# A change to a kernel

A Trainium2 kernel in Tile. Each change is traced through the code before it is run; then its result is given, and at the end why.

## The inputs

From the reference program:

~~~python
D_MODEL = 1024
BATCH = 1
SEQ = 512
DEPTH = 1
D_CONV = D_MODEL
CONV_WIDTH = 3
MLA_HEADS = 8
QK_NOPE = 128
QK_ROPE = 64
V_HEAD = 128
Q_LORA = 256
KV_LORA = 128
ROPE_THETA = 10000.0
Q_BLOCK = 128
MEM_LEN = 256
MEM_HEADS = 4
MEM_HEAD_DIM = D_MODEL // MEM_HEADS
N_EXPERTS = 16
EXPERT_FF = 1024
CAPACITY_FACTOR = 2
EPS = 1e-6
IN_COLS = 3 * D_CONV + Q_LORA + KV_LORA + QK_ROPE + 2 * D_MODEL
kernel_name = "hybrid_conv_mla_ec_moe_encoder"
_drawn_inputs = setup_inputs
def setup_inputs(seed: int = 0) -> dict:
    key = jax.random.key(seed)
    ks = jax.random.split(key, 32)
    def w(k, shape, fan_in):
        return jax.random.normal(k, shape, jnp.float32) * fan_in ** -0.5
    def g(k, shape):
        return 1.0 + 0.02 * jax.random.normal(k, shape, jnp.float32)
    def bias(k, shape):
        return 0.02 * jax.random.normal(k, shape, jnp.float32)
    L = DEPTH
    return {
        "x": jax.random.normal(ks[0], (BATCH, SEQ, D_MODEL), jnp.float32),
        "mem": jax.random.normal(ks[1], (BATCH, MEM_LEN, D_MODEL), jnp.float32),
        "norm_mix_g": g(ks[2], (L, D_MODEL)),
        "w_in": w(ks[3], (L, D_MODEL, IN_COLS), D_MODEL),
        "conv_w": w(ks[4], (L, CONV_WIDTH, D_CONV), CONV_WIDTH),
        "conv_b": bias(ks[5], (L, D_CONV)),
        "w_conv_out": w(ks[6], (L, D_CONV, D_MODEL), D_CONV),
        "q_norm_g": g(ks[7], (L, Q_LORA)),
        "w_uq": w(ks[8], (L, Q_LORA, MLA_HEADS * (QK_NOPE + QK_ROPE)), Q_LORA),
        "kv_norm_g": g(ks[9], (L, KV_LORA)),
        "w_ukv": w(ks[10], (L, KV_LORA, MLA_HEADS * (QK_NOPE + V_HEAD)), KV_LORA),
        "w_mla_out": w(ks[11], (L, MLA_HEADS * V_HEAD, D_MODEL), MLA_HEADS * V_HEAD),
        "b_gate": bias(ks[12], (L, 2 * D_MODEL)),
        "w_mix_out": w(ks[13], (L, D_MODEL, D_MODEL), D_MODEL),
        "norm_mem_g": g(ks[14], (L, D_MODEL)),
        "norm_memkv_g": g(ks[15], (L, D_MODEL)),
        "w_mem_q": w(ks[16], (L, D_MODEL, MEM_HEADS * MEM_HEAD_DIM), D_MODEL),
        "w_mem_kv": w(ks[17], (L, D_MODEL, 2 * MEM_HEADS * MEM_HEAD_DIM), D_MODEL),
        "w_mem_out": w(ks[18], (L, MEM_HEADS * MEM_HEAD_DIM, D_MODEL), MEM_HEADS * MEM_HEAD_DIM),
        "norm_moe_g": g(ks[19], (L, D_MODEL)),
        "w_router": w(ks[20], (L, D_MODEL, N_EXPERTS), D_MODEL),
        "w_exp_gate": w(ks[21], (L, N_EXPERTS, D_MODEL, EXPERT_FF), D_MODEL),
        "w_exp_up": w(ks[22], (L, N_EXPERTS, D_MODEL, EXPERT_FF), D_MODEL),
        "w_exp_down": w(ks[23], (L, N_EXPERTS, EXPERT_FF, D_MODEL), EXPERT_FF),
        "norm_final_g": g(ks[24], (D_MODEL,)),
    }
def setup_inputs(seed=0):
    import zlib
    import numpy as np
    out = dict(_drawn_inputs(seed))
    spreads = {}
    factors = {'conv_b': 4.179,
     'q_norm_g': 8.0,
     'kv_norm_g': 8.0,
     'b_gate': 8.0,
     'norm_mem_g': 8.0,
     'norm_memkv_g': 8.0,
     'norm_moe_g': 4.159,
     'norm_final_g': 2.852}
    for name, (base, spread) in spreads.items():
        noise = np.random.default_rng([zlib.crc32(name.encode()), seed]).standard_normal(out[name].shape)
        drawn = base * np.exp(spread * noise) if base else spread * noise
        out[name] = __import__('jax').numpy.asarray(drawn.astype(out[name].dtype))
    for name, factor in factors.items():
        out[name] = (out[name] * factor).astype(out[name].dtype)
    return out
~~~

## The kernel

This version passes the check below. Parts that the changes do not touch are left out, as marked.

~~~python
import numpy as np
from collections import deque
from contextlib import ExitStack
from itertools import chain
import concourse.bass as bass
import concourse.tile as tile
from concourse import mybir
from concourse._compat import with_exitstack
FT = mybir.dt.float32
FR = mybir.dt.float32r
IT = mybir.dt.int32
AF = mybir.ActivationFunctionType
OP = mybir.AluOpType
AX = mybir.AxisListType
T, D = 512, 1024
KT = 8
NT = 4
H, DN, DR, DV = 8, 128, 64, 128
QL, KL = 256, 128
M, MH = 256, 4
E, F, C = 16, 1024, 64
EPS = 1e-6
SLOT = 2048
NSLOT = 22
SPLIT_AHEAD = 2
MEM_RESERVE, RES_MM, RES_X = 4, 0, 2
MO0, MOP = 25, 4
LAG, PJ = 3, 5
GA, GB = 2, 2
WARM3, WARM, WARM2, TOP0, EV1, EV2, EV3 = 1, 4, 2, 1, 1, 2, 1
S_GMIX, S_CW, S_CB, S_QG, S_KVG, S_BG = 0, 8, 32, 40, 42, 43
S_GMEM, S_GMKV, S_GMOE, S_GFIN, S_WR = 59, 67, 75, 83, 91
S_ID = S_WR + KT * E
S_SEL = S_ID + 128
S_IOTA = S_SEL + E
S_N = S_TRI = S_IOTA + C
ENTRIES = ([("cq", 0), ("cq", 1), ("ckv", 0), ("kr", 0)]
           + [(n, i) for i in range(KT) for n in ("xc", "gc", "gb")]
           + [(n, i) for i in range(KT) for n in ("gcv", "co")]
           + [("gml", i) for i in range(KT)]
           + [("uk", 0), ("uv", 0)] + [("uq", i) for i in range(H // 2)]
           + [("mo", i) for i in range(KT)]
           + [("mix", i) for i in range(KT)]
           + [("mk", i) for i in range(KT)]
           + [("mv", i) for i in range(KT)]
           + [("mq", i) for i in range(KT)]
           + [("mm", i) for i in range(KT)])
ENTRY_INDEX = {e: i for i, e in enumerate(ENTRIES)}
NCHUNK = (len(ENTRIES) + 1) // 2
PAIR_CHUNKS = 24
NXCHUNK = E // 2 * PAIR_CHUNKS
SPARE = KT - 1
@with_exitstack
def layer_kernel(ctx: ExitStack, tc: tile.TileContext, x, mem, small, rope, dense, experts, out):
    nc = tc.nc
    V, A, PE = nc.vector, nc.scalar, nc.tensor
    cst = ctx.enter_context(tc.tile_pool(name="cst", bufs=1))
    scrp = ctx.enter_context(tc.tile_pool(name="scr", bufs=8))
    minip = ctx.enter_context(tc.tile_pool(name="mini", bufs=3))
    slotp = ctx.enter_context(tc.tile_pool(name="slots", bufs=1))
    psp = ctx.enter_context(tc.tile_pool(name="ps", bufs=1, space=bass.MemoryType.PSUM))
    ctx.enter_context(tc.manual_schedule())
    uid = [0]
    def nm(s):
        uid[0] += 1
        return f"{s}_{uid[0]}"
    free_slots, free_banks = deque(range(NSLOT)), deque(range(8))
    class Slot:
        def __init__(self, dt, name):
            assert free_slots, f"no slot for {name}"
            self.i = free_slots.popleft()
            self.t = slotp.tile([128, SLOT], dt, name=nm(name), tag=f"slot{self.i}")
        def v(self, pat, **kw):
            return self.t.rearrange("p (" + pat + ") -> p " + pat, **kw)
        def free(self):
            free_slots.append(self.i)
    class Bank:
        def __init__(self, name="bank"):
            assert free_banks, "no bank"
            self.i = free_banks.popleft()
            self.t = psp.tile([128, 512], FT, name=nm(name), tag=f"bank{self.i}")
        def free(self):
            free_banks.append(self.i)
    def scr(dt=FT, name="scr"):
        return scrp.tile([128, 512], dt, name=nm(name), tag="scr")
    def mini(dt, name):
        return minip.tile([128, 1024], dt, name=nm(name), tag="mini")
    def cs(shape, dt=FT, name="c"):
        return cst.tile(shape, dt, name=nm(name))
    def f32(ap):
        return ap.bitcast(FT)
    def split(src, hi, lo):
        A.copy(hi, src)
        V.tensor_tensor(lo, src, f32(hi), op=OP.subtract)
    def split_scaled(src, by, hi, lo):
        A.activation(hi, src, AF.Copy, scale=by)
        V.scalar_tensor_tensor(lo, src, by, f32(hi), op0=OP.mult, op1=OP.subtract)
    raw, ent = {}, {}
    st = {"chunk": 0, "split": 0, "xchunk": 0}
    xraw = deque()
    def load_dense(upto):
        while st["chunk"] < min(upto, NCHUNK):
            s = Slot(FT, "raw")
            nc.sync.dma_start(s.t, dense[st["chunk"]])
            raw[st["chunk"]] = s
            st["chunk"] += 1
    def prep_steps(upto, ahead, pieces):
        upto = min(upto, len(ENTRIES))
        load_dense((upto + 1) // 2 + ahead)
        while st["split"] < upto:
            i = st["split"]
            r = raw[i // 2]
            src = r.t[:, (i % 2) * 1024:(i % 2 + 1) * 1024]
            s = Slot(FR, "ent")
            v = s.v("s c", s=2)
            w = 1024 // pieces
            for c in range(0, 1024, w):
                split(src[:, c:c + w], v[:, 0, c:c + w], v[:, 1, c:c + w])
                yield
            ent[i] = s
            st["split"] += 1
            if i % 2 == 1 or i == len(ENTRIES) - 1:
                raw.pop(i // 2).free()
    def prep(upto, ahead=2, pieces=1):
        for _ in prep_steps(upto, ahead, pieces):
            pass
    def load_experts(reserve):
        while st["xchunk"] < NXCHUNK and len(free_slots) > reserve:
            i = st["xchunk"]
            if i == SPARE:
                xraw.append(None)
                st["xchunk"] += 1
                continue
            s = Slot(FT, "xw")
            if i < NXCHUNK - 2:
                nc.sync.dma_start(s.t, experts[i])
            elif i == NXCHUNK - 1:
                for c in range(0, SLOT, 1024):
                    for j, t in ((i - 1, xraw[-1]), (i, s)):
                        nc.sync.dma_start(t.t[:, c:c + 1024], experts[j][:, c:c + 1024])
            xraw.append(s)
            st["xchunk"] += 1
    def load_spare():
        xraw[SPARE] = [scr(name="xs") for _ in range(4)]
        for j, t in enumerate(xraw[SPARE]):
            nc.sync.dma_start(t, experts[SPARE][:, j * 512:(j + 1) * 512])
    class Entry:
        def __init__(self, name, i, ahead=SPLIT_AHEAD):
            self.i = ENTRY_INDEX[(name, i)]
            prep(self.i + 1 + ahead)
            self.s = ent.pop(self.i)
            v = self.s.v("s c", s=2)
            self.hi, self.lo = v[:, 0], v[:, 1]
        def free(self):
            self.s.free()
    class Mac:
        def __init__(self, o, n):
            self.o, self.n, self.k = o, n, 0
        def one(self, lhsT, rhs):
            PE.matmul(self.o, lhsT, rhs, start=self.k == 0, stop=self.k == self.n - 1)
            self.k += 1
        def three(self, l, r):
            self.one(l[0], r[0])
            self.one(l[0], r[1])
            self.one(l[1], r[0])
    class Proj:
        def __init__(self, name, i, act, n=512, ahead=SPLIT_AHEAD):
            self.e, self.act, self.n = Entry(name, i, ahead), act, n
            self.b = Bank(name)
            self.m = Mac(self.b.t[:, 0:n], 3 * KT)
        def run(self, k0, k1):
            for k in range(k0, k1):
                w = slice(k * 128, k * 128 + 128)
                self.m.three((self.e.hi[:, w], self.e.lo[:, w]), self.act[k])
            if k1 == KT:
                self.e.free()
            return self.b
    def proj(name, i, act, n=512):
        return Proj(name, i, act, n).run(0, KT)
    def some(g, n):
        for _ in range(n):
            next(g, None)
    def tiny(n=1, name="tiny"):
        return cst.tile([128, n], FT, name=nm(name), tag=f"tiny{n}", bufs=8)
    def col(o):
        return sm[:, o:o + 1]
    xv = x.rearrange("(a p) d -> p a d", p=128)
    xs = [Slot(FT, "x") for _ in range(2)]
    xt = [xs[a // 2].v("a d", a=2)[:, a % 2] for a in range(NT)]
    nc.sync.dma_start(xt[0], xv[:, 0])
    sm = cs([128, S_N], name="small")
    ident = sm[:, S_ID:S_ID + 128]
    nc.sync.dma_start(ident, small[:, S_ID:S_ID + 128])
    for a in range(1, NT):
        nc.sync.dma_start(xt[a], xv[:, a])
    nc.sync.dma_start(sm[:, 0:S_ID], small[:, 0:S_ID])
    raw[0] = Slot(FT, "raw")
    for h in range(2):
        nc.sync.dma_start(raw[0].t[:, h * 1024:(h + 1) * 1024], dense[0][:, h * 1024:(h + 1) * 1024])
    st["chunk"] = 1
    nc.sync.dma_start(sm[:, S_SEL:S_N], small[:, S_SEL:S_N])
    load_dense(3)
    eps = cs([128, 1], name="eps")
    V.memset(eps, EPS)
    table = cs([128, 1], name="table")
    def load_table(func):
        A.activation(table, eps, func)
    load_table(AF.Sqrt)
    one = cs([128, 1], name="one")
    V.memset(one, 1.0)
    ones = one.to_broadcast([128, 128])
    ones_r = cs([128, 1], FR, name="one_r")
    V.tensor_copy(ones_r, one)
    ones_r = ones_r.to_broadcast([128, 128])
    def keep_warm(b, n):
        for _ in range(n):
            PE.matmul(b.t, ones, one.to_broadcast([128, 512]), start=True, stop=True)
    pads = []
    for i in range(2):
        p = mini(FT, "pad")
        V.memset(p[:, 0:1], 0.0)
        V.memset(p[:, T + 1:T + 2], 0.0)
        pads.append(p)
    def rstd_parts(ss, width, n=1):
        m, r, t = tiny(n), tiny(n), tiny(n)
        A.activation(r, ss, AF.Sqrt, bias=eps, scale=1.0 / width)
        V.tensor_scalar(m, ss, 1.0 / width, EPS, op0=OP.mult, op1=OP.add)
        V.reciprocal(r, r)
        if n == 1:
            V.tensor_scalar(t, m, r, r, op0=OP.mult, op1=OP.mult)
        else:
            V.tensor_tensor(t, m, r, op=OP.mult)
            V.tensor_tensor(t, t, r, op=OP.mult)
        V.tensor_scalar(t, t, -0.5, 1.5, op0=OP.mult, op1=OP.add)
        return r, t
    def rstd(ss, width, n=1, out=None):
        r, t = rstd_parts(ss, width, n)
        out = tiny(n) if out is None else out
        V.tensor_tensor(out, r, t, op=OP.mult)
        return out
    def sq_act(src, acc):
        A.activation(scr(name="junk"), src, AF.Square, accum_out=acc)
    def sq_dve(src, acc):
        V.scalar_tensor_tensor(scr(name="junk"), src, 1.0, src, op0=OP.mult, op1=OP.mult, accum_out=acc)
    def evac_scaled(src, gj, hi, lo):
        A.activation(hi, src, AF.Identity, scale=gj)
        V.scalar_tensor_tensor(lo, src, gj, f32(hi), op0=OP.mult, op1=OP.subtract)
    def transpose_scaled(rows, g, dst):
        w = len(rows) * 128
        m = 512 // w
        for j0 in range(0, KT, m):
            b = Bank("tr")
            for j in range(j0, j0 + m):
                for a, r in enumerate(rows):
                    o = (j - j0) * w + a * 128
                    PE.transpose(b.t[:, o:o + 128], r[:, j * 128:(j + 1) * 128], ident)
            for j in range(j0, j0 + m):
                evac_scaled(b.t[:, (j - j0) * w:(j - j0 + 1) * w], col(g + j), *dst[j])
            b.free()
            yield
    def act_slots(n, name):
        ss = [Slot(FR, name) for _ in range(n // 2)]
        vs = [s.v("k s t", k=2, s=2) for s in ss]
        return ss, [(vs[k // 2][:, k % 2, 0], vs[k // 2][:, k % 2, 1]) for k in range(n)]
    hs = [Slot(FT, "hs") for _ in range(2)]
    ht = [hs[a // 2].v("a d", a=2)[:, a % 2] for a in range(NT)]
    tb = [Bank("tr") for _ in range(KT)]
    keep_warm(tb[0], 4)
    for a in range(NT):
        sa = tiny()
        A.activation(ht[a], xt[a], AF.Square, accum_out=sa)
        r, t = rstd_parts(sa, D)
        for n in range(1 if a < NT - 1 else 2):
            c = slice(n * 512, n * 512 + 512) if a == NT - 1 else slice(0, D)
            V.tensor_scalar(ht[a][:, c], xt[a][:, c], r, t, op0=OP.mult, op1=OP.mult)
        for j in range(KT):
            PE.transpose(tb[j].t[:, a * 128:(a + 1) * 128], ht[a][:, j * 128:(j + 1) * 128], ident)
    h_slots, hT = act_slots(KT, "hT")
    prep(1, pieces=2)
    for j in range(KT):
        evac_scaled(tb[j].t, col(S_GMIX + j), *hT[j])
        tb[j].free()
        if j == PJ:
            prep(2)
    for s in hs + xs:
        s.free()
    lat = Slot(FR, "lat")
    lv = lat.v("k s t", k=2, s=2)
    cqT = [(lv[:, k, 0], lv[:, k, 1]) for k in range(2)]
    lat2 = Slot(FR, "lat2")
    l2 = lat2.v("k s t", k=2, s=2)
    ckvT, krT = (l2[:, 0, 0], l2[:, 0, 1]), (l2[:, 1, 0], l2[:, 1, 1])
    ropes = mini(FT, "rope")
    nc.sync.dma_start(ropes, rope)
    cosT, sinT = ropes[:, 0:512], ropes[:, 512:1024]
    def square(b):
        q, hi, lo = scr(name="sq"), scr(FR, "sqh"), scr(FR, "sql")
        A.activation(q, b.t, AF.Square)
        split(q, hi, lo)
        return hi, lo
    def pair(p, k):
        w = slice(k * 128, k * 128 + 128)
        p.m.one(p.e.hi[:, w], hT[k][0])
        p.m.one(p.e.lo[:, w], hT[k][0])
    def rest(p, k):
        p.m.one(p.e.hi[:, k * 128:k * 128 + 128], hT[k][1])
    p0 = Proj("cq", 0, hT)
    for k in range(KT):
        pair(p0, k)
        if k >= LAG:
            rest(p0, k - LAG)
    p1 = Proj("cq", 1, hT)
    for k in range(KT):
        if k < LAG:
            rest(p0, KT - LAG + k)
        if k == LAG:
            p0.e.free()
            q0 = square(p0.b)
        pair(p1, k)
    for k in range(KT):
        rest(p1, k)
    p1.e.free()
    b_cq = [p0.b, p1.b]
    q1 = square(b_cq[1])
    b_ckv = proj("ckv", 0, hT)
    q2 = square(b_ckv)
    b_kr = proj("kr", 0, hT)
    t1, t2 = scr(), scr()
    V.tensor_tensor(t1[0:64], b_kr.t[0:64], cosT[0:64], op=OP.mult)
    V.tensor_tensor(t2[0:64], b_kr.t[64:128], sinT[64:128], op=OP.mult)
    b_kr.free()
    kr = scr()
    V.tensor_tensor(kr[0:64], t1[0:64], t2[0:64], op=OP.add)
    A.copy(krT[0][0:64], kr[0:64])
    V.tensor_tensor(krT[1][0:64], kr[0:64], f32(krT[0])[0:64], op=OP.subtract)
    A.copy(krT[0][64:128], f32(krT[0])[0:64])
    V.tensor_copy(krT[1][64:128], f32(krT[1])[0:64])
    def latent_sums():
        b1, b2 = Bank("ssq"), Bank("sskv")
        for b, parts in ((b1, q0 + q1), (b2, q2)):
            m = Mac(b.t, len(parts))
            for q in parts:
                m.one(ones_r, q)
        return b1, b2
    def latent_norm(b, src, g, width):
        m, r, t = scr(), scr(), scr()
        V.tensor_scalar(m, b.t, 1.0 / width, EPS, op0=OP.mult, op1=OP.add)
        b.free()
        A.activation(r, m, AF.Sqrt)
        V.reciprocal(r, r)
        yield
        V.tensor_tensor(t, m, r, op=OP.mult)
        V.tensor_tensor(t, t, r, op=OP.mult)
        yield
        V.tensor_scalar(t, t, -0.5, 1.5, op0=OP.mult, op1=OP.add)
        V.tensor_tensor(r, r, t, op=OP.mult)
        yield
        for k, (bb, (hi, lo)) in enumerate(src):
            n = scr()
            V.scalar_tensor_tensor(n, bb.t, col(g + k), r, op0=OP.mult, op1=OP.mult)
            bb.free()
            split(n, hi, lo)
            yield
    y_slots, yT = act_slots(KT, "yT")
    for i in range(KT):
        b = proj("xc", i, hT)
        xc = scr()
        A.copy(xc, b.t)
        b.free()
# ... lines 370 to 377 left out
        w = [col(S_CW + k * KT + i) for k in range(3)]
        c0, c1, c2 = scr(), scr(), scr()
        V.tensor_scalar(c0, v[:, 0:T], w[0], None, op0=OP.mult)
        V.scalar_tensor_tensor(c1, v[:, 1:T + 1], w[1], c0, op0=OP.mult, op1=OP.add)
        V.scalar_tensor_tensor(c2, v[:, 2:T + 2], w[2], c1, op0=OP.mult, op1=OP.add)
        b = proj("gb", i, hT)
        y = scr()
        V.scalar_tensor_tensor(y, c2, col(S_CB + i), b.t, op0=OP.add, op1=OP.mult)
        b.free()
        split(y, *yT[i])
        next(norms, None)
    load_table(AF.Sigmoid)
    mc_s = [Slot(FT, "mc") for _ in range(2)]
    mc = [mc_s[i // 4].v("k t", k=4)[:, i % 4] for i in range(KT)]
    for i in range(KT):
        b = proj("gcv", i, hT)
        g = scr()
        A.activation(g, b.t, AF.Sigmoid, bias=col(S_BG + i))
        b.free()
        b = proj("co", i, yT)
        V.tensor_tensor(mc[i], b.t, g, op=OP.mult)
# ... lines 399 to 415 left out
    def evac_late(f, b, *args):
        def g():
            f(b.t, *args)
            b.free()
        late.append(g)
    def flush():
        for g in late:
            g()
        late.clear()
    def values(n, kt):
# ... lines 426 to 435 left out
        Mac(b.t, 3).three((ckvT[0][:, ks], ckvT[1][:, ks]), (e.hi[:, c], e.lo[:, c]))
        evac_late(split, b, *vv[n][kt])
        if n == 1 and kt == NT - 1:
            e.free()
    heads, qrope, uq = {}, {}, {}
    scale = float((DN + DR) ** -0.5)
    def head_k(h):
        s = Slot(FR, "qk")
        w = s.v("q s t", q=2, s=2)
        heads[h] = (s, (w[:, 0, 0], w[:, 0, 1]), (w[:, 1, 0], w[:, 1, 1]))
        b = Bank("kn")
        c = slice(h * 128, h * 128 + 128)
        Mac(b.t, 3).three((e_uk.hi[:, c], e_uk.lo[:, c]), ckvT)
        evac_late(split, b, *heads[h][2])
        if h == H - 1:
            e_uk.free()
    def uq_mac(e, o, part):
        m = Mac(o, 6)
        for k in range(2):
            c = slice(part * 256 + k * 128, part * 256 + k * 128 + 128)
            m.three((e.hi[:, c], e.lo[:, c]), cqT[k])
    def head_q(h):
        e = uq[h // 2]
        b = Bank("qn")
        uq_mac(e, b.t, h % 2)
        evac_late(split_scaled, b, scale, *heads[h][1])
        if h % 2 == 1:
            uq.pop(h // 2).free()
    def pair_rope(hp):
# ... lines 465 to 467 left out
        yield
        sw, r = scr(name="sw"), scr(name="rot")
        for o in range(0, 128, 64):
            A.copy(sw[o:o + 32], b.t[o + 32:o + 64])
# ... lines 472 to 474 left out
        V.tensor_tensor(r, b.t, cosT, op=OP.mult)
        b.free()
        yield
        V.tensor_tensor(sw, sw, sinT, op=OP.mult)
        V.tensor_tensor(r, r, sw, op=OP.add)
# ... lines 480 to 488 left out
    S, ST, P, PT = {}, {}, {}, {}
    def scores(u):
        h, qt = divmod(u, NT)
        b = S[u] = Bank("sc")
        m = Mac(b.t, 5)
        qs = slice(qt * 128, qt * 128 + 128)
        q, k = heads[h][1], heads[h][2]
        m.three((q[0][:, qs], q[1][:, qs]), k)
        for k in krT:
            m.one(qrope[h][:, qs], k)
        if qt == NT - 1:
            heads[h][0].free()
    def smax(u):
        s4 = ST[u] = tiny(4)
        V.tensor_reduce(s4[:, 0:1], S[u].t, axis=AX.X, op=OP.max, negate=True)
    def sexp(u):
        s4, b = ST[u], S.pop(u)
        P[u] = scr(name="p")
        A.activation(P[u], b.t, AF.Exp, bias=s4[:, 0:1], accum_out=s4[:, 1:2])
        b.free()
    def srecip(u):
        V.reciprocal(ST[u][:, 2:3], ST[u][:, 1:2])
    def snorm(u):
        A.activation(P[u], P[u], AF.Copy, scale=ST.pop(u)[:, 2:3])
    TB = {}
    def ptrans(u):
        p = P.pop(u)
        b = TB[u] = Bank("pt")
        for kt in range(NT):
            PE.transpose(b.t[:, kt * 128:(kt + 1) * 128], p[:, kt * 128:(kt + 1) * 128], ident)
    def pevac(u, part):
        half, i = divmod(u, 2)
        if part == 0 and i == 0:
            s = Slot(FR, "pt")
            PT[half] = (s, s.v("s k q", s=2, k=NT))
        src = TB[u].t.rearrange("p (k q) -> p k q", k=NT)
        hi, lo = (PT[half][1][:, x, :, i * 128:(i + 1) * 128] for x in range(2))
        if part == 0:
            A.copy(hi, src)
        else:
            V.tensor_tensor(lo, src, f32(hi), op=OP.subtract)
            TB.pop(u).free()
    def pv(half):
# ... lines 532 to 549 left out
        hi, lo = oT[h]
        evac_late(lambda t: split(t[:, 0:256], hi[:, qs], lo[:, qs]), b)
    uq[0] = Entry("uq", 0, ahead=0)
    g = pair_rope(0)
# ... lines 554 to 572 left out
    NU = H * NT
# ... lines 574 to 639 left out
    for i in range(KT):
# ... lines 641 to 651 left out
        else:
            b = proj("mo", i, oT)
        t0, t1 = scr(), scr()
        V.tensor_tensor(t0, b.t, gm[i], op=OP.mult)
        b.free()
        V.tensor_tensor(t1, t0, mc[i], op=OP.add)
        split(t1, *mxT[i])
        if i == 3:
            gm_s[0].free()
# ... lines 661 to 677 left out
    class Rows:
        def __init__(self, name, n, src, nt):
            self.name, self.n, self.src = name, n, src
            self.banks = [Bank(name) for _ in range(nt)]
            self.macs = [Mac(b.t, 3 * KT) for b in self.banks]
            self.e = {}
        def entry(self, kp):
            self.e[kp] = Entry(self.name, self.n * 4 + kp)
        def part(self, kp, rows, kks=(0, 1)):
            e = self.e[kp]
            for kk in kks:
                c = slice(kk * 512, kk * 512 + 512)
                hi, lo = self.src[kp * 2 + kk]
                for a in rows:
                    ts = slice(a * 128, a * 128 + 128)
                    self.macs[a].three((hi[:, ts], lo[:, ts]), (e.hi[:, c], e.lo[:, c]))
        def step(self, kp):
            self.entry(kp)
            for a in range(0, len(self.banks), 2):
                self.part(kp, (a, a + 1))
            self.e.pop(kp).free()
        def done(self, f):
            for a, b in enumerate(self.banks):
                f(a, b)
                b.free()
    ss1 = cs([128, NT, 2], name="ss1")
    def add_x(n):
        def f(a, b):
            c = slice(n * 512, n * 512 + 512)
            V.tensor_tensor(xt[a][:, c], b.t, xt[a][:, c], op=OP.add)
            sq_act(xt[a][:, c], ss1[:, a, n:n + 1])
        return f
# ... lines 710 to 730 left out
    def mem_key(i):
        b = proj("mk", i, mT, n=M)
        split(b.t[:, 0:M], *mk[i])
        b.free()
    mem_key(0)
# ... lines 736 to 751 left out
    for n in range(2):
        r_ = Rows("mv", n, mT, 2)
        c = slice(n * 512, n * 512 + 512)
        for kp in range(4):
            r_.step(kp)
            if n == 0:
                next(tr, None)
        r_.done(lambda a, b: split(b.t, mvv[a][:, 0, c], mvv[a][:, 1, c]))
        if n == 0:
            for s in hs:
# ... lines 762 to 766 left out
    MS, MST, MP, MPT = {}, {}, {}, {}
    def mem_q(i):
        h, c = divmod(i, 2)
        if c == 0:
            s = Slot(FR, "mq")
            w = s.v("k s t", k=2, s=2)
            mq[h] = (s, [(w[:, k, 0], w[:, k, 1]) for k in range(2)])
        b = proj("mq", i, hmT)
        split(b.t, *mq[h][1][c])
        b.free()
    def mem_scores(u):
# ... lines 778 to 789 left out
    def mem_softmax(u):
# ... lines 791 to 793 left out
        V.tensor_scalar(s8[:, 1], s8[:, 0], -mscale, None, op0=OP.mult)
        p = MP[u] = scr(name="mp")
        for q in range(2):
            A.activation(p[:, q * M:(q + 1) * M], b.t[:, q * M:(q + 1) * M], AF.Exp,
                         bias=s8[:, 1, q:q + 1], scale=mscale, accum_out=s8[:, 2, q:q + 1])
        b.free()
        V.reciprocal(s8[:, 3], s8[:, 2])
# ... lines 801 to 804 left out
    def mem_ptrans(u):
        p = MP.pop(u)
        w = mpt_s[u % 4 // 2].v("u s k q", u=2, s=2, k=2)[:, u % 2]
        b = Bank("mpt")
        for q in range(2):
            for kt in range(2):
                PE.transpose(b.t[:, kt * 256 + q * 128:kt * 256 + q * 128 + 128],
                             p[:, q * M + kt * 128:q * M + kt * 128 + 128], ident)
        split(b.t.rearrange("p (k q) -> p k q", k=2), w[:, 0], w[:, 1])
        b.free()
        MPT[u] = w
    def mem_pv(u):
# ... lines 817 to 830 left out
        for dv in range(2):
            hi, lo = moT[h * 2 + dv]
            split(b.t[:, dv * 256:(dv + 1) * 256], hi[:, qs], lo[:, qs])
        b.free()
    mem_q(0)
    mem_q(1)
    NMU = MH * 2
    for u in range(NMU + 2):
# ... lines 839 to 862 left out
        if u == NMU:
            prep(ENTRY_INDEX["mm", 6] + 1)
        load_experts(MEM_RESERVE)
    r_.step(3)
    for s in mv_s + mpt_s:
# ... lines 868 to 875 left out
    def add_x2(n, a, b, pieces=1):
        w = 512 // pieces
        for i in range(pieces):
            V.tensor_tensor(xt[a][:, n * 512 + i * w:n * 512 + (i + 1) * w], b.t[:, i * w:(i + 1) * w],
                            xt[a][:, n * 512 + i * w:n * 512 + (i + 1) * w], op=OP.add)
    def sq_x2(n, a):
        c = slice(n * 512, n * 512 + 512)
        sq_act(xt[a][:, c], ss2[:, a, n:n + 1])
    def xtrans(n, a, js=range(4), eng=None, b=None):
# ... lines 885 to 890 left out
        if js[0] == 0:
            xT[n, a] = scr(name="xT").rearrange("p (k t) -> p k t", k=4)
        d = xT[n, a][:, js[0]:js[-1] + 1]
        src = b.t.rearrange("p (k t) -> p k t", k=4)[:, js[0]:js[-1] + 1]
        if eng is A:
            A.copy(d, src)
        else:
            V.tensor_copy(d, src)
        if js[-1] == 3:
            b.free()
    def logits(a, half):
        if half == 0:
            bl[a] = Bank("logits")
        o = bl[a].t
        for g in range(4):
            k = half * 4 + g
            PE.matmul(o[32 * g:32 * g + 32, 0:128], sm[:, S_WR + k * E:S_WR + k * E + 32],
                      xT[half, a][:, g], start=half == 0, stop=half == 1)
        if half == 1:
            A.copy(lg[a % 2], o[:, 0:128])
    def logits_sum(a):
        o = bl[a].t
        PE.matmul(o[:, 128:128 + E], lg[a % 2], sm[:, S_SEL:S_SEL + E], start=True, stop=True)
        bl[a].t = o[:, 128:]
# ... lines 915 to 919 left out
        V.tensor_scalar(i.bitcast(IT), m.bitcast(IT), 1, None, op0=OP.logical_shift_right)
# ... lines 921 to 923 left out
        V.scalar_tensor_tensor(q, y, m, y, op0=OP.mult, op1=OP.mult)
# ... lines 925 to 927 left out
        V.tensor_tensor(y, y, t, op=OP.mult)
        yield
        V.scalar_tensor_tensor(q, y, m, y, op0=OP.mult, op1=OP.mult)
# ... lines 931 to 933 left out
        V.tensor_tensor(t, t, q, op=OP.mult)
        yield
        V.scalar_tensor_tensor(o, t, 1.875, y, op0=OP.add, op1=OP.mult)
        yield
    def lmax(a):
        V.tensor_reduce(rs[:, a, 0:1], bl[a].t[:, 0:E], axis=AX.X, op=OP.max)
        yield
        V.tensor_scalar(rs[:, a, 1:2], rs[:, a, 0:1], r2[:, a:a + 1], -1.0, op0=OP.mult, op1=OP.mult)
        yield
    def lexp(a):
        A.activation(aff[:, a], bl[a].t[:, 0:E], AF.Exp, bias=rs[:, a, 1:2], scale=r2[:, a:a + 1],
                     accum_out=rs[:, a, 2:3])
        bl[a].free()
        yield
        V.reciprocal(rs[:, a, 3:4], rs[:, a, 2:3])
        yield
        V.tensor_scalar(aff[:, a], aff[:, a], rs[:, a, 3:4], None, op0=OP.mult)
        yield
# ... lines 952 to 958 left out
    def affinity(a):
        b = Bank("affT")
        PE.transpose(b.t[0:E, 0:128], aff[:, a], ident)
        for h in range(2):
            A.copy(best[a][32 * h:32 * h + E, -64:], b.t[0:E, h * 64:h * 64 + 64])
        b.free()
    def top(a):
        for r in range(C // 8):
            m8 = best[a + 1][:, r * 8:r * 8 + 8]
            V.max(m8, best[a])
            yield
            if r < C // 8 - 1:
                V.match_replace(best[a], m8, best[a], -1.0)
                yield
    def weave(g, other, every=1):
        for i, _ in enumerate(g):
            if i % every == 0:
                next(other, None)
    def add0(a, b):
        add_x2(0, a, b)
        sq_x2(0, a)
    r_.done(add0)
    r_ = Rows("mm", 1, moT, NT)
    for kp in range(4):
        r_.entry(kp)
    load_experts(RES_MM)
    tops = chain()
    for a in range(NT):
# ... lines 987 to 1004 left out
            weave(chain(lmax(a - 1), lexp(a - 1)), tops, EV2)
        r_.part(2, [a], [1])
        if a:
            xtrans(0, a, eng=A)
        r_.part(3, [a])
        if a == NT - 1:
            break
        add_x2(1, a, r_.banks[a])
        r_.banks[a].free()
        if a:
            affinity(a - 1)
        sq_x2(1, a)
        some(tops, 15)
    for e in r_.e.values():
        e.free()
    for s in mo_s:
        s.free()
    load_experts(0)
    add_x2(1, a, r_.banks[a], 2)
    r_.banks[a].free()
    affinity(a - 1)
    logits(a, 0)
    sq_x2(1, a)
    b = xtrans(1, a, range(2), A)
    xtrans(1, a, range(2, 4), A, b)
    tops = chain(tops, top(a - 1))
    some(tops, TOP0)
    weave(norm2(a), tops, EV3)
    logits(a, 1)
    logits_sum(a)
    weave(chain(lmax(a), lexp(a)), tops, EV2)
    affinity(a)
    load_experts(0)
    load_spare()
    load_table(AF.Silu)
    for _ in chain(tops, top(a)):
        pass
    last = cand[0:E, 704:704 + 3 * C].rearrange("p (k c) -> p k c", k=3)
    V.tensor_copy(last[:, 0], best[NT][32:32 + E])
    V.tensor_tensor(last[:, 1], best[NT][0:E], last[:, 0, ::-1], op=OP.max)
    V.tensor_reduce(last[:, 2, 0:1], last[:, 1], axis=AX.X, op=OP.min)
    b = Bank("warm")
    keep_warm(b, WARM)
    bt = Bank("thr")
    PE.transpose(bt.t[:, 0:E], last[:, 2, 0:1].to_broadcast([E, 128]), ident[0:E, 0:E])
    flag = aux[:, 384:512].rearrange("p (s a e) -> p s a e", s=2, a=NT)
    thr = bt.t[:, None, 0:E].to_broadcast([128, NT, E])
    V.tensor_tensor(flag[:, 0], aff, thr, op=OP.is_gt)
    V.tensor_tensor(flag[:, 1], aff, thr, op=OP.is_equal)
    bt.free()
    over = aux[:, 512:512 + E]
    V.tensor_reduce(over, flag[:, 0].rearrange("p a e -> p e a"), axis=AX.X, op=OP.add)
    bc = Bank("cum")
    cum = bc.t[:, 0:2 * NT * E].rearrange("p (s a e) -> p s a e", s=2, a=NT)
    PE.matmul(cum, tri, flag, start=True, stop=False)
    for a in range(NT - 1):
        PE.matmul(cum[:, :, a + 1:], ones, flag[:, :, a:a + 1].to_broadcast([128, 2, NT - 1 - a, E]),
                  start=False, stop=False)
    PE.matmul(cum[:, 1], ones, over[:, None].to_broadcast([128, NT, E]), start=False, stop=True)
    pos = aux[:, 640:768].rearrange("p (s a e) -> p s a e", s=2, a=NT)
    plT = cs([128, NT, E], name="plT")
    V.tensor_tensor(pos, flag, cum, op=OP.mult)
    V.tensor_tensor(plT, pos[:, 0], pos[:, 1], op=OP.add)
    bc.free()
    keep_warm(b, WARM2)
    b.free()
    iota = sm[:, S_IOTA:S_IOTA + C]
    XG, gcol, OH, OHT = {}, {}, {}, {}
    def gather(p):
        w0 = OH[p] = scr(name="oh").rearrange("p (a c) -> p a c", a=NT)
        w = scr(name="ohr").rearrange("p (a c) -> p a c", a=NT)
        V.tensor_tensor(w0.rearrange("p a (e c) -> p a e c", e=2),
                        plT[:, :, 2 * p:2 * p + 2, None].to_broadcast([128, NT, 2, C]),
                        iota[:, None, None, :].to_broadcast([128, NT, 2, C]), op=OP.is_equal)
        V.tensor_tensor(w, w0, r2[:, :, None].to_broadcast([128, NT, 128]), op=OP.mult)
        XG[p] = mini(FT, "xg").rearrange("p (k c) -> p k c", k=KT)
        for k in range(KT):
            b = Bank("xg")
            for a in range(NT):
                PE.matmul(b.t[:, 0:128], xt[a][:, k * 128:(k + 1) * 128], w[:, a], start=a == 0, stop=a == NT - 1)
            V.tensor_scalar(XG[p][:, k], b.t[:, 0:128], col(S_GMOE + k), None, op0=OP.mult)
            b.free()
            yield
    def pair_prep(p):
        w = OH.pop(p)
        b = Bank("gcol")
        for a in range(NT):
            PE.matmul(b.t[:, 0:2], w[:, a], aff[:, a, 2 * p:2 * p + 2], start=a == 0, stop=a == NT - 1)
        gcol[p] = tiny(name="gcol")
        V.tensor_copy(gcol[p][0:64], b.t[0:64, 0:1])
        V.tensor_copy(gcol[p][64:128], b.t[64:128, 1:2])
        b.free()
        b = Bank("oht")
        for a in range(NT):
            PE.transpose(b.t[:, a * 128:(a + 1) * 128], w[:, a], ident)
        OHT[p] = scr(FR, "oht")
        A.copy(OHT[p], b.t)
        b.free()
    gu_sb, aT = {}, {}
    def gu_part(e, b, kh):
        cg, cu = xraw.popleft(), xraw.popleft()
        wg, wu = cg.v("k f", k=4), cu.v("k f", k=4)
        p, q = divmod(e, 2)
        for k in range(4):
            kk = kh * 4 + k
            lt = XG[p][:, kk, q * C:(q + 1) * C]
            PE.matmul(b.t[0:64], lt, wg[:, k], start=kk == 0, stop=kk == KT - 1)
            PE.matmul(b.t[64:128], lt, wu[:, k], start=kk == 0, stop=kk == KT - 1)
        cg.free()
        cu.free()
        load_experts(RES_X)
    def gu_evac(e, b, n):
        s = scr(name="gu")
        A.copy(s, b.t)
        b.free()
        gu_sb[e, n] = s
    def gu_half(e, n, mid=None):
        b = Bank("gu")
        gu_part(e, b, 0)
        if mid is not None:
            mid()
        gu_part(e, b, 1)
        gu_evac(e, b, n)
    def gu_wide(e, then):
        bs = [Bank("gu") for _ in range(2)]
        for k in range(KT):
            c = xraw.popleft()
            spare = (e, k) == (0, SPARE)
            w = c if spare else [c.t[:, j * 512:(j + 1) * 512] for j in range(4)]
            lt = XG[0][:, k, e * C:(e + 1) * C]
            for n in range(2):
                PE.matmul(bs[n].t[0:64], lt, w[n], start=k == 0, stop=k == KT - 1)
                PE.matmul(bs[n].t[64:128], lt, w[2 + n], start=k == 0, stop=k == KT - 1)
            if not spare:
                c.free()
            load_experts(RES_X)
            then(k)
        for n in range(2):
            gu_evac(e, bs[n], n)
    def act_half(e, n):
        s = gu_sb.pop((e, n))
        b = Bank("guT")
        for j in range(4):
            PE.transpose(b.t[:, j * 128:(j + 1) * 128], s[:, j * 128:(j + 1) * 128], ident)
        w = b.t.rearrange("p (j s c) -> p j s c", j=4, s=2)
        if n == 0:
            aT[e] = scr(name="aT").rearrange("p (k c) -> p k c", k=KT)
        sg = scr(name="sg")[:, 0:256].rearrange("p (j c) -> p j c", j=4)
        A.activation(sg, w[:, :, 0], AF.Silu)
        V.tensor_tensor(aT[e][:, n * 4:n * 4 + 4], w[:, :, 1], sg, op=OP.mult)
        b.free()
    def down(p, mid, each, then=None):
        ys = Slot(FR, "y")
        yv = ys.v("n s d", n=2, s=2)
        for n in range(2):
            b = Bank(f"y{n}")
            for kh in range(2):
                cs_ = [xraw.popleft(), xraw.popleft()]
                if (n, kh) == (0, 1):
                    mid()
                for kk in range(4):
                    if then is not None:
                        then(n, kh * 4 + kk, yv)
                    k = kh * 4 + kk
                    for q in range(2):
                        if (q, n, kk) == (1, 0, 0) and then is not None:
                            bw = Bank("warm")
                            keep_warm(bw, WARM3)
                            bw.free()
                        w = cs_[q].v("k d", k=4)
                        PE.matmul(b.t[q * 64:q * 64 + 64], aT[2 * p + q][:, k], w[:, kk],
                                  start=k == 0, stop=k == KT - 1)
                for c in cs_:
                    c.free()
                load_experts(RES_X)
                some(each, GB)
            A.activation(yv[:, n, 0], b.t, AF.Identity, scale=gcol[p])
            V.scalar_tensor_tensor(yv[:, n, 1], b.t, gcol[p], f32(yv[:, n, 0]), op0=OP.mult, op1=OP.subtract)
            b.free()
        return ys, yv
    acc_s, acc = [], []
    def combine(p, ys, yv):
        if p == 0:
            acc_s.extend(Slot(FT, "acc") for _ in range(2))
            acc.extend(acc_s[a // 2].v("a d", a=2)[:, a % 2] for a in range(NT))
        for a in range(NT):
            for n in range(2):
                b = Bank("cb")
                for s in range(2):
                    PE.matmul(b.t, OHT[p][:, a * 128:(a + 1) * 128], yv[:, n, s], start=s == 0, stop=s == 1)
                c = slice(n * 512, (n + 1) * 512)
                V.tensor_tensor(acc[a][:, c], b.t, (acc if p else xt)[a][:, c], op=OP.add)
                b.free()
        ys.free()
    NP = E // 2
    FP = NP - 1
    ov = out.rearrange("(a p) d -> p a d", p=128)
    sf = cs([128, NT, 3], name="ssf")
    fin = {}
    def spread_gain(n):
        b = Bank("gf")
        for j in range(4):
            g = sm[:, S_GFIN + n * 4 + j:S_GFIN + n * 4 + j + 1].to_broadcast([128, 128])
            PE.matmul(b.t[:, j * 128:(j + 1) * 128], g, ident, start=True, stop=True)
        A.copy(gf[:, n * 512:n * 512 + 512], b.t)
        b.free()
    def last_mm(b, a, yv, n, s, start):
        PE.matmul(b.t, OHT[FP][:, a * 128:(a + 1) * 128], yv[:, n, s], start=start, stop=s == 1)
    def tail_half0(yv, tiles):
        bs = [Bank("fin") for _ in tiles]
        for s in range(2):
            for b, a in zip(bs, tiles):
                last_mm(b, a, yv, 0, s, s == 0)
        for b, a in zip(bs, tiles):
            x = acc[a][:, 0:512]
            V.tensor_tensor(x, b.t, x, op=OP.add)
            b.free()
            sq_act(x, sf[:, a, 0:1])
            V.tensor_tensor(x, x, gf[:, 0:512], op=OP.mult)
            V.tensor_scalar(sf[:, a, 2:3], sf[:, a, 0:1], 1.0 / D, EPS, op0=OP.mult, op1=OP.add)
    def preload(a):
        fin[a] = Bank("fin")
        PE.matmul(fin[a].t, ident, acc[a][:, 512:1024], start=True, stop=False)
    def tail(n, k, yv):
        if n == 0 and k == 4:
            preload(2)
        if n == 1 and k == 0:
            tail_half0(yv, range(3))
        if n == 1 and k == 2:
            tail_half0(yv, [3])
    gat = gather(0)
    for _ in range(2):
        next(gat)
    pend = None
    for p in range(NP):
        last = p == NP - 1
        for q in range(2):
            e = 2 * p + q
            if e == 0:
                gu_wide(0, lambda k: next(gat, None))
                continue
            if e == 1:
                steps = {1: lambda: act_half(0, 0), 3: lambda: act_half(0, 1), 5: lambda: pair_prep(0)}
                gu_wide(1, lambda k: steps.get(k, int)())
            else:
                gu_half(e, 0, mid=(lambda: act_half(e - 1, 1)) if q else None)
            if q == 0:
                pair_prep(p)
                if pend is not None:
                    combine(*pend)
                    pend = None
                if last:
                    for s in xs:
                        s.free()
                    gf = Slot(FT, "gf").t
            if last and q == 1:
                preload(0)
                preload(1)
            if e > 1:
                gu_half(e, 1, mid=lambda: act_half(e, 0))
            if last and q == 0:
                spread_gain(0)
                spread_gain(1)
        gat = iter(()) if last else gather(p + 1)
        some(gat, GA)
        if p == 0:
            act_half(1, 0)
        def mid():
            act_half(2 * p + 1, 1)
            if last:
                load_table(AF.Sqrt)
        pend = (p, *down(p, mid, gat, then=tail if last else None))
    yv = pend[2]
    LA = NT - 1
    fin[LA] = Bank("fin")
    for s in range(2):
        for a in (LA, 0, 1, 2):
            last_mm(fin[a], a, yv, 1, s, a == LA and s == 0)
    x = acc[LA][:, 512:1024]
    def last_root(a):
        m, r, t = tiny(), tiny(), tiny()
        A.activation(r, sf[:, a, 1:2], AF.Sqrt, scale=1.0 / D, bias=sf[:, a, 2:3])
        V.scalar_tensor_tensor(m, sf[:, a, 1:2], 1.0 / D, sf[:, a, 2:3], op0=OP.mult, op1=OP.add)
        return m, r, t
    def last_norm(m, r, t):
        V.reciprocal(r, r)
        V.tensor_scalar(t, m, r, r, op0=OP.mult, op1=OP.mult)
        V.tensor_scalar(t, t, -0.5, 1.5, op0=OP.mult, op1=OP.add)
        V.tensor_tensor(r, r, t, op=OP.mult)
    def last_scale(a, p):
        o, r = Slot(FT, "out").t[:, 0:D], p[1]
        A.activation(o[:, 0:512], acc[a][:, 0:512], AF.Copy, scale=r)
        V.scalar_tensor_tensor(o[:, 512:1024], x if a == LA else fin[a].t, r, gf[:, 512:1024],
                               op0=OP.mult, op1=OP.mult)
        nc.sync.dma_start(ov[:, a], o)
    def last_sq(a):
        sq_act(x if a == LA else fin[a].t, sf[:, a, 1:2])
    V.tensor_tensor(x, fin[LA].t, x, op=OP.add)
    last_sq(0)
    p = last_root(0)
    for a in range(NT):
        last_norm(*p)
        if a < LA:
            last_sq(a + 1)
            nxt = last_root(a + 1)
        last_scale(a, p)
        p = nxt
def _colmajor(w):
    k, n = w.shape
    return w.reshape(k // 128, 128, n // 128, 128).transpose(2, 1, 0, 3).reshape(n // 128, 128, k)
def _rowpairs(w):
    return w.reshape(4, 2, 128, 2, 512).transpose(3, 0, 2, 1, 4).reshape(8, 128, 1024)
def _dense(i):
    w_in = i["w_in"][0]
    o = np.cumsum([0, D, D, D, QL, KL, DR, 2 * D])
    part = {n: w_in[:, o[k]:o[k + 1]] for k, n in enumerate(("xc", "gb", "gc", "cq", "ckv", "kr", "gl"))}
    kr = part.pop("kr")
    part["kr"] = np.concatenate([kr, kr[:, 32:], kr[:, :32]], 1)
    gl = part.pop("gl")
    part["gcv"], part["gml"] = gl[:, :D], gl[:, D:]
    part["co"], part["mo"] = i["w_conv_out"][0], i["w_mla_out"][0]
    part["mk"], part["mq"] = i["w_mem_kv"][0][:, :D], i["w_mem_q"][0]
    ent = {}
    for n, w in part.items():
        for c, a in enumerate(_colmajor(w)):
            ent[n, c] = a
    for n, w in (("mix", i["w_mix_out"][0]), ("mv", i["w_mem_kv"][0][:, D:]), ("mm", i["w_mem_out"][0])):
        for c, a in enumerate(_rowpairs(w)):
            ent[n, c] = a
    ukv = i["w_ukv"][0].reshape(KL, H, 2, 128)
    ent["uk", 0] = ukv[:, :, 0].reshape(KL, H * 128)
    ent["uv", 0] = ukv[:, :, 1].reshape(KL, H * 128)
    uq = i["w_uq"][0].reshape(2, 128, H, DN + DR)
    for p in range(H // 2):
        a, b = uq[:, :, 2 * p], uq[:, :, 2 * p + 1]
        ra, rb = a[..., DN:], b[..., DN:]
        parts = [a[..., :DN], b[..., :DN], np.concatenate([ra, rb], -1)]
        ent["uq", p] = np.zeros((128, 1024), np.float32)
        ent["uq", p][:, :768] = np.stack(parts, 0).transpose(2, 0, 1, 3).reshape(128, 768)
    out = np.zeros((NCHUNK, 128, 2, 1024), np.float32)
    for k, e in enumerate(ENTRIES):
        out[k // 2, :, k % 2] = ent[e]
    return out.reshape(NCHUNK, 128, SLOT)
def _experts(i):
    gu = np.stack([i["w_exp_gate"][0], i["w_exp_up"][0]], 1)
    gu = gu.reshape(E, 2, 2, 4, 128, 2, 512).transpose(0, 5, 2, 1, 4, 3, 6)
    dn = i["w_exp_down"][0].reshape(E // 2, 2, 2, 4, 128, 2, 512).transpose(0, 5, 2, 1, 4, 3, 6)
    out = np.empty((E // 2, PAIR_CHUNKS, 128, SLOT), np.float32)
    out[:, :16] = gu.reshape(E // 2, 16, 128, SLOT)
    wide = np.stack([i["w_exp_gate"][0, :2], i["w_exp_up"][0, :2]], 2)
    out[0, :16] = wide.reshape(16, 128, SLOT)
    out[:, 16:] = dn.reshape(E // 2, 8, 128, SLOT)
    return out.reshape(NXCHUNK, 128, SLOT)
def _small(i):
    s = np.zeros((128, S_N + 128), np.float32)
    def put(o, v):
        v = v.reshape(-1, 128).T
        s[:, o:o + v.shape[1]] = v
# ... lines 1363 to 1379 left out
def _rope():
    ex = np.arange(0, DR, 2, dtype=np.float32) / np.float32(DR)
    inv = np.float32(1.0) / (10000.0 ** ex.astype(np.float64)).astype(np.float32)
    ang = (np.arange(T, dtype=np.float32)[:, None] * inv[None, :]).T
    c, s = np.cos(ang), np.sin(ang)
    return np.concatenate([np.concatenate([c, c, c, c], 0), np.concatenate([-s, s, -s, s], 0)], 1).astype(np.float32)
def kernel(**inputs):
# ... lines 1387 to 1393 left out
    for name, a in laid.items():
        a = np.ascontiguousarray(a)
        arrays[f"in_{name}_dram"] = a
        args.append(nc.dram_tensor(f"in_{name}_dram", a.shape, mybir.dt.from_np(a.dtype), kind="ExternalInput").ap())
    args.append(nc.dram_tensor("out_0_dram", (T, D), FT, kind="ExternalOutput").ap())
# ... lines 1399 to 1403 left out
~~~

## The check

Each version is built for the chip and then run in the instruction-level simulator with its race detector on. The run must end, and the outputs must be finite and agree with the reference within bounds. A version can fail by a data race, a semaphore race, a deadlock, NaN or inf, wrong values, a read of memory that it has not written, or a refusal by the build. The simulator fills memory that was never written with NaN and refuses most reads of bytes that still belong to an earlier tile. Tile gives a tile its slot at its first write; tiles of one tag take their slots in the order in which the code first writes them, while other ready work may be reordered; a deadlock over slots is found when the kernel is built.

## Change 1, to the kernel above

~~~diff
--- before.py
+++ after.py
@@ -23,10 +23,11 @@
 SLOT = 2048
 NSLOT = 22
 SPLIT_AHEAD = 2
-MEM_RESERVE, RES_MM, RES_X = 4, 0, 2
+MEM_RESERVE, RES_MM = 4, 0
 MO0, MOP = 25, 4
 LAG, PJ = 3, 5
-GA, GB = 2, 2
+RS = 0
+GA, GB = 2, 1
 WARM3, WARM, WARM2, TOP0, EV1, EV2, EV3 = 1, 4, 2, 1, 1, 2, 1
 S_GMIX, S_CW, S_CB, S_QG, S_KVG, S_BG = 0, 8, 32, 40, 42, 43
 S_GMEM, S_GMKV, S_GMOE, S_GFIN, S_WR = 59, 67, 75, 83, 91
@@ -96,7 +97,7 @@
         A.activation(hi, src, AF.Copy, scale=by)
         V.scalar_tensor_tensor(lo, src, by, f32(hi), op0=OP.mult, op1=OP.subtract)
     raw, ent = {}, {}
-    st = {"chunk": 0, "split": 0, "xchunk": 0}
+    st = {"res": 1, "chunk": 0, "split": 0, "xchunk": 0}
     xraw = deque()
     def load_dense(upto):
         while st["chunk"] < min(upto, NCHUNK):
@@ -1112,7 +1113,7 @@
             PE.matmul(b.t[64:128], lt, wu[:, k], start=kk == 0, stop=kk == KT - 1)
         cg.free()
         cu.free()
-        load_experts(RES_X)
+        load_experts(st["res"])
     def gu_evac(e, b, n):
         s = scr(name="gu")
         A.copy(s, b.t)
@@ -1137,7 +1138,7 @@
                 PE.matmul(bs[n].t[64:128], lt, w[2 + n], start=k == 0, stop=k == KT - 1)
             if not spare:
                 c.free()
-            load_experts(RES_X)
+            load_experts(st["res"])
             then(k)
         for n in range(2):
             gu_evac(e, bs[n], n)
@@ -1155,6 +1156,8 @@
         b.free()
     def down(p, mid, each, then=None):
         ys = Slot(FR, "y")
+        if p == 0:
+            st["res"] = RS
         yv = ys.v("n s d", n=2, s=2)
         for n in range(2):
             b = Bank(f"y{n}")
@@ -1176,7 +1179,7 @@
                                   start=k == 0, stop=k == KT - 1)
                 for c in cs_:
                     c.free()
-                load_experts(RES_X)
+                load_experts(st["res"])
                 some(each, GB)
             A.activation(yv[:, n, 0], b.t, AF.Identity, scale=gcol[p])
             V.scalar_tensor_tensor(yv[:, n, 1], b.t, gcol[p], f32(yv[:, n, 0]), op0=OP.mult, op1=OP.subtract)
@@ -1240,6 +1243,8 @@
         last = p == NP - 1
         for q in range(2):
             e = 2 * p + q
+            if e == 2:
+                st["res"] = 2
             if e == 0:
                 gu_wide(0, lambda k: next(gat, None))
                 continue
~~~

### Trace

1. The diff, in its order.
   - Constants: `RES_X` goes. `RS = 0` comes in. `GB` falls from 2 to 1.
   - `st` gains `"res": 1`, a trace-time Python integer.
   - `gu_part`, `gu_wide` and `down`: `load_experts(RES_X)` becomes `load_experts(st["res"])`. This touches tags `slot0` to `slot21`.
   - `down`: after `ys = Slot(FR, "y")`, `st["res"] = RS` when `p == 0`.
   - Main loop: `st["res"] = 2` when `e == 2`.
   - `some(each, GB)` now advances the gather generator once per call. This touches the `XG[p]` tile (tag `mini`, 1024 columns) and the `xg` banks.

2. Names. Could `RES_X` survive in a printed line? Its three uses, in `gu_part`, `gu_wide` and `down`, are all replaced, and `st` is a dict closed over by all three. The key `"res"` exists before the first use. This closes.

3. Slots during pair 0. `load_experts(reserve)` loads while `len(free_slots) > reserve`. Before the experts, `load_experts(0)` leaves 0 free.
   - `gu_wide(0)`, k=0: `c.free()` makes 1 free, 1 > 1 is false, so no load.
   - k=1: 2 free, one load, 1 free.
   - k=7 (`SPARE`): nothing is freed, 1 stays free.
   - `gu_wide(1)`: every k frees one and loads one, and ends with 1 free.

   Does `ys = Slot(...)` in `down(0)` meet the assert `free_slots`? One slot is free, so it pops and leaves 0. The slot popped is the one that the last k of `gu_wide(1)` freed, since the deque pops left and appends right. Its readers are matmuls that come earlier in the code than the writes of `yv`. No cycle arises.

4. Slots from `down(0)` to `combine(0)`. With `st["res"] = 0`, each of the four groups frees 2 and loads 2, ending at 0 free. Then `e == 2` sets the reserve to 2.
   - First `gu_part(2, b, 0)`: 2 free, 2 > 2 is false, no load.
   - `gu_part(2, b, 1)`: 4 free, two loads, 2 free.
   - `combine(0, ...)` asks for two `acc` slots: 2 to 0, and the assert holds. `ys.free()` then gives 1.
   - `gu_half(2, 1)`: 3 free, one load, 2 free; from here the reserve is 2 as before.
   - `down(1)` takes one for `ys`, leaving 1.

   The `acc` slots are those of the chunks consumed by `gu_part(2, b, 1)`, whose matmuls come before the adds that write `acc`. The load that takes the old `ys` slot comes in the code after the combine matmuls that read it. This closes as well.

5. Order of `xraw`. Can `xraw[-1]` at `i == NXCHUNK - 1` be anything other than chunk i-1? Each pass appends exactly one entry, so the last entry is i-1 unless the deque was emptied. The deque holds well over a dozen chunks, so it is not. `load_spare` indexes `xraw[SPARE]` before any popleft, unchanged.

6. The gather, which `GB` governs. `gather(p)` has this loop:
   `for k in range(KT): ... V.tensor_scalar(XG[p][:, k], b.t[:, 0:128], ...) ... yield`
   One `next` writes one k. The first `next` also makes `OH[p]` and the `XG[p]` tile. Eight `next` calls are needed to write k=0 to 7.
   For pair 0: `for _ in range(2): next(gat)` gives 2, and `gu_wide(0, lambda k: next(gat, None))` gives up to 8 more. Column k of `XG[0]` is ahead of its read: at step k it has k+2 columns written. This closes for pair 0.

7. Is the gather of pair 1 complete before it is read? The calls on it:
   - `gat = ... gather(p + 1)` then `some(gat, GA)` with `GA = 2`: k=0 and 1.
   - `down` receives it as `each`. Its loops are `for n in range(2)` and `for kh in range(2)`, with `some(each, GB)` once per (n, kh): 4 calls. With `GB = 1` they write k=2, 3, 4, 5.

   Total: 6. Before the change the total was 2 + 4·2 = 10, which covers 8.
   Does anything drain the rest? At p=1 the loop takes `gu_half(e, 0, ...)`, whose `mid` is None for q=0 and `act_half` for q=1. `pair_prep(1)` uses `OH` only. `combine` does not touch `gat`. `gat` is then rebound to `gather(2)`. The `gu_wide` lambda that advanced `gat` runs only for e=0. Nothing writes k=6 and 7.

8. The reader. `gu_half(2, 0)` calls `gu_part(2, b, 1)`, where `kk = kh * 4 + k` runs 4, 5, 6, 7 and
   `lt = XG[p][:, kk, q * C:(q + 1) * C]` feeds `PE.matmul(b.t[0:64], lt, wg[:, k], ...)`.
   At kk=6 it reads columns 768 to 831 of the `XG[1]` tile, at kk=7 columns 896 to 959. Neither was written under this tile.

9. What the bytes hold. The tile is `mini(FT, "xg")`, tag `mini`, 3 buffers. Earlier tiles of that tag include the two pads, `ropes` and `XG[0]`. The bytes at 768 to 1023 of the slot were either written for an earlier tile or never written. Either way the read has no writer under `XG[1]`, and the simulator refuses stale bytes and holds NaN in fresh ones.

10. Later pairs repeat it: for p=1 to 6 `gather(p + 1)` again gets 2 + 4 steps. No `xg` bank leaks, since `b.free()` comes before each `yield`. Middle pair p=4 and last pair p=7 miss k=6 and 7 alike.

11. Weighing. The reserve bookkeeping holds at each allocation point traced: 1 free for `ys`, 2 for `acc`. The drop of `GB` leaves two of eight blocks of each `XG[p]`, p ≥ 1, unwritten, and the matmuls of expert 2 read them on every schedule. The build has no visible reason to stop first: shapes are as before, no `xg` bank leaks, and the slot counts hold at each allocation point traced. The forecast is a refused read of unwritten or foreign bytes at expert 2, kk=6; NaN or wrong values would be only its further consequence.

Verdict before the run: it reads memory that it has not written, or goes out of bounds (chance of passing: 2 in 100).

### Result

The version read memory that it had not written, or went out of bounds.

~~~text
RuntimeError: Attempt to read data for sbuf tensor xg_852_5618 (id: 571) accessed memory that's potentially conflicting with
  - rope_47_224 (line 88, id: 44)
  - cand_724_4970 (line 88, id: 483)
~~~

## Trying a fix

Steps 7 and 8 found it: tile `xg_852_5618` is read where its own blocks were never written, over bytes of `rope_47_224` and `cand_724_4970`. The gather needs two more advances before its readers; `GA = 4` supplies them and keeps the change's `GB = 1`.

~~~diff
--- before.py
+++ after.py
@@ -28,5 +28,5 @@
 LAG, PJ = 3, 5
 RS = 0
-GA, GB = 2, 1
+GA, GB = 4, 1
 WARM3, WARM, WARM2, TOP0, EV1, EV2, EV3 = 1, 4, 2, 1, 1, 2, 1
 S_GMIX, S_CW, S_CB, S_QG, S_KVG, S_BG = 0, 8, 32, 40, 42, 43
~~~

`some(gat, GA)` writes blocks 0 to 3 and the four groups of `down` write 4 to 7, exactly eight, for every pair from 1 on. The tiles are still made at the first `next`, in the same order, and each `xg` bank is freed before its `yield`. The count has no slack, but none is needed. The remaining risk is the new slot reserve, whose counts of 1, 0 and 2 free slots hold at each allocation. Chance of passing: 93 in 100.

The patched version passed the check.

The pass confirms the advance count and runs the slot reserve of the change to the end; the patched version was not run on a chip. The patch cures the fault: every `XG[p]` from pair 1 on gets 4 + 4 advances. It keeps `GB = 1` and gives up the small `GA`, so four blocks, not two, are emitted ahead of `down`. Draining `gat` after `down` returns and before the next `gu_half` reads `XG` would also mend it; a drain just before `gat` is rebound would come after those reads.

## Why change 1 failed

The deciding rule comes from the code: `gather(p)` fills one of its `KT` blocks per advance, and every block that `gu_part` reads needs its advance before that read. The message supplies the check that refuses leftover bytes. Before the change, `GB = 2` protected these reads.

A chip would be harmed. By the code, the gate and up matmuls would contract two of eight blocks over leftover data, giving wrong expert outputs (not run).

The trace in hindsight. Step 7 decided it, and step 8 named the reader. The slot counts of steps 3 and 4 agree with a recount.

One phrase in step 7 is false: "`pair_prep(1)` uses `OH` only". It also reads `aff` and `ident`, although it advances no gather.

Step 9 left open whether the bytes were stale or fresh. The message settles that for the refused read, naming a `rope` tile, which the step listed, and a `cand` tile, which it did not. `cand` is allocated in left-out lines.

The failing version was built and reached the simulator, so no slot assert fired and no slot deadlock was found at the build, as steps 3 and 4 expected. Its run stopped at the read. The patched version keeps the `st["res"]` lines and passed to the end, which agrees with steps 3 to 5 and shows no second fault behind the first.

To carry over. When a change lowers how often an interleaved generator is advanced, add up every advance it gets before its consumer reads. Compare that total with the number of blocks which have to be written by then, separately for the first pair and for the later ones.
